# A change to a kernel

A Trainium2 kernel in Tile for eight cores. Each change is traced through the code before it is run; then its result is given, and at the end why.

## The inputs

From the reference program:

~~~python
D_MODEL = 1024
BATCH = 1
SEQ = 1024
DEPTH = 1
N_HEADS_A = 16
N_KV_A = 2
HEAD_DIM_A = 64
GROUP_A = N_HEADS_A // N_KV_A
CMP_BLOCK = 32
CMP_STRIDE = 16
CMP_HIDDEN = 128
SEL_BLOCK = 64
SEL_TOPK = 16
WINDOW = 512
Q_BLOCK = 128
N_HEADS_R = 4
KEY_DIM_R = 128
VAL_DIM_R = 256
RET_CHUNK = 128
D_FF = ((8 * D_MODEL + 767) // 768) * 256
ROPE_THETA = 10000.0
EPS = 1e-6
NEG = -1e30
BIG = 1e9
W_Q_A = N_HEADS_A * HEAD_DIM_A
W_KV_A = 3 * 2 * N_KV_A * HEAD_DIM_A
W_G_A = 3 * N_HEADS_A
W_Q_R = N_HEADS_R * KEY_DIM_R
W_K_R = N_HEADS_R * KEY_DIM_R
W_V_R = N_HEADS_R * VAL_DIM_R
W_G_R = N_HEADS_R * VAL_DIM_R
W_MERGE = 2 * D_MODEL
IN_WIDTHS = (W_Q_A, W_KV_A, W_G_A, W_Q_R, W_K_R, W_V_R, W_G_R, W_MERGE)
IN_SPLITS = tuple(int(v) for v in np.cumsum(IN_WIDTHS)[:-1])
N_IN = sum(IN_WIDTHS)
kernel_name = "nsa_retention_gated_hybrid_block"
_drawn_inputs = setup_float32
def setup_float32(seed: int = 0) -> dict:
    key = jax.random.key(0)
    ks = jax.random.split(key, 20)
    f32 = jnp.float32
    L = DEPTH
    nrm = lambda k, shape, s: jax.random.normal(k, shape, f32) * s
    gain = lambda k: 1.0 + 0.1 * jax.random.normal(k, (L, D_MODEL), f32)
    cmp_in = CMP_BLOCK * HEAD_DIM_A
    return {
        "x": jax.random.normal(ks[0], (BATCH, SEQ, D_MODEL), f32),
        "g_pre_mix": gain(ks[1]),
        "w_in": nrm(ks[2], (L, D_MODEL, N_IN), D_MODEL ** -0.5),
        "cmp_pos_k": nrm(ks[3], (L, CMP_BLOCK, HEAD_DIM_A), 0.1),
        "cmp_w1_k": nrm(ks[4], (L, cmp_in, CMP_HIDDEN), cmp_in ** -0.5),
        "cmp_w2_k": nrm(ks[5], (L, CMP_HIDDEN, HEAD_DIM_A), CMP_HIDDEN ** -0.5),
        "cmp_pos_v": nrm(ks[6], (L, CMP_BLOCK, HEAD_DIM_A), 0.1),
        "cmp_w1_v": nrm(ks[7], (L, cmp_in, CMP_HIDDEN), cmp_in ** -0.5),
        "cmp_w2_v": nrm(ks[8], (L, CMP_HIDDEN, HEAD_DIM_A), CMP_HIDDEN ** -0.5),
        "w_branch_a": nrm(ks[9], (L, N_HEADS_A * HEAD_DIM_A, D_MODEL), (N_HEADS_A * HEAD_DIM_A) ** -0.5),
        "w_branch_b": nrm(ks[10], (L, N_HEADS_R * VAL_DIM_R, D_MODEL), (N_HEADS_R * VAL_DIM_R) ** -0.5),
        "w_out": nrm(ks[11], (L, D_MODEL, D_MODEL), D_MODEL ** -0.5),
        "g_post_mix": gain(ks[12]),
        "g_pre_ffn": gain(ks[13]),
        "w_ffn_gate": nrm(ks[14], (L, D_MODEL, D_FF), D_MODEL ** -0.5),
        "w_ffn_up": nrm(ks[15], (L, D_MODEL, D_FF), D_MODEL ** -0.5),
        "w_ffn_down": nrm(ks[16], (L, D_FF, D_MODEL), D_FF ** -0.5),
        "g_post_ffn": gain(ks[17]),
    }
def setup_float32(seed=0):
    import zlib
    import numpy as np
    out = dict(_drawn_inputs(seed))
    spreads = {}
    factors = {'cmp_pos_k': 8.0}
    for name, (base, spread) in spreads.items():
        noise = np.random.default_rng([zlib.crc32(name.encode()), seed]).standard_normal(out[name].shape)
        drawn = base * np.exp(spread * noise) if base else spread * noise
        out[name] = __import__('jax').numpy.asarray(drawn.astype(out[name].dtype))
    for name, factor in factors.items():
        out[name] = (out[name] * factor).astype(out[name].dtype)
    return out
def setup_inputs():
    return {k: jnp.asarray(v).astype(jnp.bfloat16) for k, v in setup_float32(0).items()}
~~~

## The kernel

This version passes the check below.

~~~python
from contextlib import ExitStack
import numpy as np
import ml_dtypes
import concourse.bass as bass
import concourse.tile as tile
from concourse.kernels.custom_comms.operand import DstId, remote_transfer
from concourse.libnrt import PhysicalAddress, get_dma_mask_from_physical, logical_to_physical_core_id
from concourse import mybir
BF = mybir.dt.bfloat16
F32 = mybir.dt.float32
ACT = mybir.ActivationFunctionType
ALU = mybir.AluOpType
AX = mybir.AxisListType
GROUPS = [list(range(8))]
NPBF = ml_dtypes.bfloat16
S = 1024
D = 1024
P = 128
KT = 8
NT = 8
DFF = 2816
FT = DFF // P
HT = FT // 2
EPS = 1e-6
NEG = -1e30
O_KV = 1024
O_GA = O_KV + 768
O_QR = O_GA + 48
O_KR = O_QR + 512
O_VR = O_KR + 512
O_GR = O_VR + 1024
O_M = O_GR + 1024
def input_shard_spec():
    return {}
def _tables():
    pos = np.arange(S, dtype=np.float64)
    def rope(d):
        half = d // 2
        inv = (10000.0 ** (-np.arange(half, dtype=np.float64) * 2.0 / d))
        ang = (pos[None, :] * inv[:, None])
        c, s = np.cos(ang), np.sin(ang)
        return np.concatenate([c, c], 0), np.concatenate([s, s], 0)
    c64, s64 = rope(64)
    c128, s128 = rope(128)
    cs = np.stack([
        np.concatenate([c64, c64], 0),
        np.concatenate([s64, s64], 0),
        c128, s128], 1)
    def rot_t(d):
        half = d // 2
        r = np.zeros((d, d))
        for i in range(half):
            r[i, i + half] = -1.0
            r[i + half, i] = 1.0
        return r.T
    r64 = np.zeros((P, P))
    r64[:64, :64] = rot_t(64)
    r64[64:, 64:] = rot_t(64)
    kk = np.arange(P)[:, None]
    qq = np.arange(P)[None, :]
    m_diag_q = np.where(qq.T.reshape(-1, 1) >= kk.reshape(1, -1), 0.0, NEG)
    m_edge_k = np.where(kk > qq, 0.0, NEG)
    m_edge_q = m_edge_k.T
    mats = np.concatenate([
        np.eye(P), r64, rot_t(128),
        m_diag_q, m_edge_q], 1)
    n = np.arange(64)
    t = np.arange(S)
    valid = (n[None, :] * 16 + 31 <= t[:, None]) & (n[None, :] < 63)
    mc = np.where(valid, 0.0, NEG)
    mcq = mc.reshape(NT, P, 64).transpose(1, 0, 2)
    mcq = np.concatenate([mcq, np.broadcast_to(m_edge_q[:, None], (P, NT, P))], 2).reshape(P, NT * 192)
    mck = np.full((P, NT, P), NEG)
    mck[:64] = mc.T.reshape(64, NT, P)
    mck = mck.reshape(P, NT * P)
    i = np.arange(P, dtype=np.float64)
    rt = np.zeros((8, P, 5 * P + 3), np.float32)
    sc = 128.0 ** -0.5
    for c in range(8):
        h = c // 2
        lg = np.log1p(-(2.0 ** (-5.0 - h)))
        diff = i[None, :] - i[:, None]
        dec = np.where(diff >= 0, np.exp(lg * np.maximum(diff, 0)), 0.0)
        rt[c, :, 0:P] = dec * sc
        rt[c, :, P:2 * P] = np.exp(lg * (diff + P)) * sc
        rt[c, :, 2 * P:3 * P] = dec * sc
        rt[c, :, 3 * P:5 * P] = (np.exp(lg * (np.arange(2 * P) + 1.0)) * sc)[None, :]
        rt[c, :, 5 * P] = np.exp(lg * (2 * P - 1.0 - i))
        rt[c, :, 5 * P + 1] = np.exp(lg * (P - 1.0 - i))
        rt[c, :, 5 * P + 2] = np.exp(lg * 2 * P)
    return (cs.astype(NPBF), mats.astype(NPBF),
            np.concatenate([mcq, mck], 1).astype(NPBF), rt)
def kernel(tc, ins, outs):
    nc = tc.nc
    cs_np, mats_np, mc_np, rt_np = _tables()
    d_cs = nc.inline_tensor(cs_np, name="t_rope")
    d_mats = nc.inline_tensor(mats_np, name="t_mats")
    d_mc = nc.inline_tensor(mc_np, name="t_cmask")
    d_rt = nc.inline_tensor(rt_np, name="t_ret")
    x = ins["x"][0]
    w_in = ins["w_in"][0].rearrange("(k p) c -> p k c", p=P)
    pid = nc.sync.partition_id()
    grp = nc.sync.snap(pid // 4)
    tg = nc.sync.snap(pid % 4)
    half = nc.sync.snap(pid % 2)
    with ExitStack() as es:
        ENG = mybir.EngineType
        es.enter_context(tc.manual_schedule(engines={ENG.PE, ENG.DVE, ENG.Activation, ENG.Pool}))
        con = es.enter_context(tc.sbuf_pool(name="con", bufs=1))
        wp = es.enter_context(tc.sbuf_pool(name="wp", bufs=5))
        sm = es.enter_context(tc.sbuf_pool(name="sm", bufs=4))
        ps2 = es.enter_context(tc.psum_pool(name="ps2", bufs=3))
        psa = es.enter_context(tc.psum_pool(name="psa", bufs=1))
        psb = es.enter_context(tc.psum_pool(name="psb", bufs=1))
        turn = []
        def mm(shape, dt, name):
            turn.append(0)
            return (psa if len(turn) % 2 else psb).tile(shape, dt, name=name, tag="mm")
        aes = ExitStack()
        fes = ExitStack()
        tc.swap_default_side()
        at = aes.enter_context(tc.sbuf_pool(name="at", bufs=1))
        tmp = aes.enter_context(tc.sbuf_pool(name="atmp", bufs=2))
        fr = fes.enter_context(tc.sbuf_pool(name="fr", bufs=1))
        ftm = fes.enter_context(tc.sbuf_pool(name="ftm", bufs=2))
        tc.swap_default_side()
        nhalf = con.tile([P, 1], F32, name="nhalf")
        nc.gpsimd.memset(nhalf[:], -0.5)
        x2 = []
        for t in range(2):
            xt = fr.tile([P, D], BF, name="x2_%d" % t)
            nc.sync.dma_start(out=xt[:], in_=x[bass.ds(tg * 256 + t * P, P), :])
            x2.append(xt)
        mats = con.tile([P, 5 * P], BF, name="mats")
        nc.scalar.dma_start(out=mats[:], in_=d_mats[:, :])
        ident = mats[:, 0:P]
        r64 = mats[:, P:2 * P]
        r128 = mats[:, 2 * P:3 * P]
        mdq = mats[:, 3 * P:4 * P]
        meq = mats[:, 4 * P:5 * P]
        gn = con.tile([16, P], BF, name="gn")
        nc.scalar.dma_start(out=gn[0:8, :], in_=ins["g_pre_mix"][0].rearrange("(k p) -> k p", p=P))
        nc.scalar.dma_start(out=gn[8:16, :], in_=ins["g_pre_ffn"][0].rearrange("(k p) -> k p", p=P))
        pn = at.tile([32, 2, 64], BF, name="pn")
        nc.scalar.dma_start(out=pn[:, 0, :], in_=ins["cmp_pos_k"][0])
        nc.scalar.dma_start(out=pn[:, 1, :], in_=ins["cmp_pos_v"][0])
        cw2 = at.tile([P, 2, 64], BF, name="cw2")
        nc.scalar.dma_start(out=cw2[:, 0, :], in_=ins["cmp_w2_k"][0])
        nc.scalar.dma_start(out=cw2[:, 1, :], in_=ins["cmp_w2_v"][0])
        def wcol(off, n):
            return w_in[:, :, bass.ds(off, n)]
        kvo = [O_KV + j * 128 + grp * 64 for j in range(6)]
        c0 = wp.tile([P, 8, 1024], BF, name="wch")
        for dst, off, n in ((768, kvo[3], 64), (832, kvo[5], 64), (896, O_GA + grp * 24, 24), (0, kvo[0], 64), (64, kvo[1], 64),
                            (128, kvo[2], 64), (192, kvo[4], 64), (256, grp * 512, 512)):
            nc.sync.dma_start(out=c0[:, :, dst:dst + n], in_=wcol(off, n))
        cs = fr.tile([P, 4, 256], BF, name="cs")
        nc.sync.dma_start(out=cs[:], in_=d_cs[:, :, bass.ds(tg * 256, 256)])
        stream = []
        def load(out, in_):
            d = nc.sync.dma_start(out=out, in_=in_)
            if len(stream) >= 4:
                tc.add_manual_dep(d.ins, stream[-4].ins.name, mybir.DependencyInfo(mybir.DependencyClass.Sync, mybir.DependencyReason.DATA), reason="short DMA queue")
            stream.append(d)
        def wload(pool, src):
            t = pool.tile([P, 8, 1024], BF, name="wch")
            for k in range(src.shape[1]):
                load(t[:, k, 0:src.shape[2]], src[:, k, :])
            return t
        c1 = wp.tile([P, 8, 1024], BF, name="wch")
        def load_qk(dst, off):
            for k in (0, 4):
                load(c1[:, k:k + 4, dst:dst + 256], w_in[:, k:k + 4, bass.ds(off, 256)])
        load_qk(0, O_QR + grp * 256)
        cw1 = fr.tile([P, 32, P], BF, name="cw1")
        for n, lo in (("cmp_w1_k", 0), ("cmp_w1_v", 64)):
            for l in (0, 8, 16, 24):
                load(cw1[lo:lo + 64, l:l + 8], ins[n][0][l * 64:(l + 8) * 64].rearrange("(l d) h -> d l h", d=64))
        load_qk(256, O_KR + grp * 256)
        mcm = at.tile([P, NT * 192 + NT * P], BF, name="mcm")
        load(mcm[:], d_mc[:, :])
        mcq = mcm[:, 0:NT * 192]
        mck = mcm[:, NT * 192:]
        for k in (0, 2, 4, 6):
            load(c1[:, k:k + 2, 512:1024], w_in[:, k:k + 2, bass.ds(O_VR + grp * 512, 512)])
        xown = con.tile([P, D], BF, name="xown")
        load(xown[:], x[bass.ds(tg * 256 + grp * P, P), :])
        rt = con.tile([P, 5 * P + 3], F32, name="rt")
        load(rt[:], d_rt[bass.ds(pid, 1), :, :].rearrange("a p f -> (a p) f"))
        pg = mm([P, 16], BF, "pg")
        nc.tensor.transpose(pg[:], gn[:], ident[0:16, 0:16])
        gpre = con.tile([P, 16], F32, name="gpre")
        nc.vector.tensor_copy(gpre[:], pg[:])
        warm = mm([P, 512], F32, "warm")
        def warm_up(n):
            for _ in range(n):
                nc.tensor.matmul(warm[:], ident, mats[:, 0:512], start=True, stop=True)
        warm_up(7)
        ks_a = at.tile([P, S], BF, name="ks_a")
        kw_a = at.tile([P, S], BF, name="kw_a")
        kcm_a = at.tile([P, P], BF, name="kcm_a")
        kcmh = at.tile([P, 64], BF, name="kcmh")
        vc_n = at.tile([P, 65], BF, name="vc_n")
        kvs = fr.tile([P, 772], BF, name="kvs")
        for b, t in ((0, kcm_a), (1, ks_a), (2, kw_a)):
            nc.gpsimd.memset(t[:, :] if b == 0 else t[64:128, :], 0.0)
            idc = at.tile([P, 1], F32, name="idc%d" % b)
            nc.vector.tensor_copy(idc[:], ident[:, 64 + b:65 + b])
            nc.vector.tensor_scalar_add(out=t[64:67, :], in0=t[64:67, :], scalar1=idc[64:67, :])
        nc.gpsimd.memset(kvs[:, 512:772], 1.0)
        nc.gpsimd.memset(kcmh[:], 0.0)
        nc.gpsimd.memset(vc_n[:], 0.0)
        nc.gpsimd.memset(vc_n[0:64, 64:65], 1.0)
        h2 = fr.tile([P, KT, 256], BF, name="h2")
        qsnd = fr.tile([P, 4, 256], BF, name="qsnd")
        rsnd = fr.tile([P, 2, 512], BF, name="rsnd")
        vsnd = fr.tile([P, 4, 2, 134], BF, name="vsnd")
        kvr = at.tile([P, 4, 772], BF, name="kvr")
        qT = at.tile([P, S], BF, name="qT")
        rrv = at.tile([P, 4, 512], BF, name="rrv")
        vrv = at.tile([P, 4, 268], BF, name="vrv")
        ces = ExitStack()
        cc = ces.enter_context(tc.collective(replica_groups=GROUPS, shared_outs=[kvr[:], qT[:], rrv[:], vrv[:]], sems=4))
        passed = cc.remote_sem_update_broadcast(cc.sems[3]).ins
        def to_group(n, pieces, outs_):
            for arm in tc.SwitchCoreId([ENG.Pool]):
                rank = arm.logical % 8
                me = arm.pa.phys
                sends = []
                for m in range(4):
                    to = logical_to_physical_core_id(arm.logical - rank + rank // 4 * 4 + m, arm.node_id_4, trn_type="TRN2")
                    free = get_dma_mask_from_physical(me, to)
                    pa = PhysicalAddress.from_phys(to)
                    ps = pieces(m, rank % 4)
                    w = 4 // len(ps)
                    for q, (dst, src) in enumerate(ps):
                        mask = sum(1 << e for e in range(4 * m + q * w, 4 * m + (q + 1) * w))
                        assert mask & free == mask
                        sends.append(remote_transfer(dst_ids=[DstId(rid=pa.rid, pnc=pa.pnc)], dma_engine_mask=mask, remote_sem=cc.sems[n].sem, src=src, dst=dst))
                cc.remote_dma_fused(sends)
            cc.wait_inc(cc.sems[n], 16, acquire=outs_)
        def rms_r(src, junk):
            ss = sm.tile([P, 1], F32, name="ss")
            nc.scalar.activation(out=junk, in_=src, func=ACT.Square, accum_out=ss[:])
            r = sm.tile([P, 1], F32, name="r")
            nc.vector.tensor_scalar(out=r[:], in0=ss[:], scalar1=1.0 / D, scalar2=EPS, op0=ALU.mult, op1=ALU.add)
            r2 = sm.tile([P, 1], F32, name="r2")
            nc.gpsimd.tensor_tensor(out=r2[:], in0=r[:], in1=nhalf[:], op=ALU.pow)
            return r2
        def norm_t(xs, dst, gcol, pt):
            for k in range(KT):
                nc.tensor.transpose(pt[:, k, :], xs[:, k * P:(k + 1) * P], ident)
            nc.vector.tensor_tensor(out=dst, in0=pt[:], in1=gcol.unsqueeze(2).to_broadcast([P, KT, P]), op=ALU.mult)
        rr = [rms_r(x2[t][:], h2[:, 4 * t:4 * t + 4, :].rearrange("p a b -> p (a b)")) for t in range(2)]
        for t in range(2):
            nc.vector.tensor_scalar_mul(out=x2[t][:], in0=x2[t][:], scalar1=rr[t][:])
        for t in range(2):
            norm_t(x2[t], h2[:, :, t * P:(t + 1) * P], gpre[:, 0:8], mm([P, KT, P], BF, "pt"))
            if t == 0:
                warm_up(2)
        def pair(w, col, scale):
            pz = ps2.tile([P, 2, 256], F32, name="pz", tag="sp")
            for u in range(2):
                for k in range(KT):
                    nc.tensor.matmul(pz[:, u, :], w[:, k, col + u * P:col + (u + 1) * P], h2[:, k, :], start=(k == 0), stop=(k == KT - 1))
            zb = ftm.tile([P, 2, 256], BF, name="zb")
            nc.scalar.mul(out=zb[:], in_=pz[:], mul=scale)
            return zb
        def rope(zb, tbl, rot):
            pr = mm([P, 2, 256], F32, "pr")
            nc.tensor.matmul(pr[:], rot, zb[:], start=True, stop=True)
            t1 = ftm.tile([P, 2, 256], BF, name="t1")
            nc.vector.tensor_mul(t1[:], zb[:], cs[:, 2 * tbl, :].unsqueeze(1).to_broadcast([P, 2, 256]))
            t2 = ftm.tile([P, 2, 256], BF, name="t2")
            nc.vector.tensor_mul(t2[:], pr[:], cs[:, 2 * tbl + 1, :].unsqueeze(1).to_broadcast([P, 2, 256]))
            return t1, t2
        def q_out(j, zb):
            t1, t2 = rope(zb, 0, r64)
            nc.vector.tensor_add(qsnd[:, 2 * j:2 * j + 2, :], t1[:], t2[:])
        def r_out(j, zb):
            t1, t2 = rope(zb, 1, r128)
            nc.vector.tensor_add(rsnd[:, :, j * 256:(j + 1) * 256], t1[:], t2[:])
        def v_out(t):
            pz = ps2.tile([P, 512], F32, name="pzv", tag="sp")
            for k in range(KT):
                nc.tensor.matmul(pz[:], h2[:, k, t * P:(t + 1) * P], c1[:, k, 512:1024], start=(k == 0), stop=(k == KT - 1))
            nc.scalar.copy(out=vsnd[:, :, t, 0:128], in_=pz[:].rearrange("p (s c) -> p s c", s=4))
        def kv_nat(t):
            pz = ps2.tile([P, 152], F32, name="pzn", tag="sp")
            for k in range(KT):
                nc.tensor.matmul(pz[:], h2[:, k, t * P:(t + 1) * P], c0[:, k, 768:920], start=(k == 0), stop=(k == KT - 1))
            nc.vector.tensor_copy(kvs[:, 512 + t * 130:512 + (t + 1) * 130].rearrange("p (o d) -> p o d", o=2)[:, :, 0:64], pz[:, 0:128].rearrange("p (o d) -> p o d", o=2))
            th = ftm.tile([P, 24], F32, name="thga")
            nc.scalar.activation(out=th[:], in_=pz[:, 128:152], func=ACT.Tanh, scale=0.5)
            nc.vector.tensor_scalar(out=vsnd[:, :, t, 128:134], in0=th[:].rearrange("p (s c) -> p s c", s=4), scalar1=0.5, scalar2=0.5, op0=ALU.mult, op1=ALU.add)
        kv_nat(0)
        zkv = pair(c0, 0, 1.0)
        kv_nat(1)
        t1, t2 = rope(zkv, 0, r64)
        nc.scalar.copy(out=kvs[64:128, 0:256], in_=zkv[64:128, 0, :])
        nc.vector.tensor_add(kvs[0:64, 0:256], t1[0:64, 0, :], t2[0:64, 0, :])
        nc.vector.tensor_add(kvs[:, 256:512], t1[:, 1, :], t2[:, 1, :])
        to_group(0, lambda m, s_: [(kvr[:, s_, :], kvs[:])], [kvr[:]])
        zq0 = pair(c0, 256, 0.125)
        zq1 = pair(c0, 512, 0.125)
        q_out(0, zq0)
        q_out(1, zq1)
        to_group(1, lambda m, s_: [(qT[:, s_ * 256:(s_ + 1) * 256], qsnd[:, m, :])], [qT[:]])
        zr0 = pair(c1, 0, 1.0)
        pp = mm([P, 32], BF, "pp")
        nc.tensor.transpose(pp[:], pn[:].rearrange("l a d -> l (a d)"), ident[0:32, 0:32])
        posT = at.tile([P, 32], BF, name="posT")
        nc.vector.tensor_copy(posT[:], pp[:])
        pbz = [mm([P, 1], F32, "pbz%d" % a) for a in range(2)]
        for l in range(32):
            for a in range(2):
                lo = 64 * a
                nc.tensor.matmul(pbz[a][:], cw1[lo:lo + 64, l, :], posT[lo:lo + 64, l:l + 1], start=(l == 0), stop=(l == 31))
        hb = at.tile([P, 2], F32, name="hb")
        for a in range(2):
            nc.vector.tensor_copy(hb[:, a:a + 1], pbz[a][:])
        def v4(t):
            return t.rearrange("p (a b) -> p a b", a=4)
        kcT = fr.tile([P, 64, 16], BF, name="kcT")
        ksh = at.tile([P, S], BF, name="ksh")
        kwh = at.tile([P, S], BF, name="kwh")
        qa = at.tile([P, 2, S], BF, name="qa")
        nc.gpsimd.memset(qa[64:128, :, :], 0.0)
        nc.vector.tensor_copy(v4(kcT[:].rearrange("p n m -> p (n m)")), kvr[:, :, 0:256])
        nc.vector.tensor_copy(v4(ks_a[0:64, :]), kvr[0:64, :, 256:512])
        nc.vector.tensor_copy(v4(ksh[64:128, :]), kvr[0:64, :, 256:512])
        ph = [mm([P, 63], F32, "ph%d" % a) for a in range(2)]
        for l in range(32):
            for a in range(2):
                lo = 64 * a
                src = kcT[lo:lo + 64, 0:63, l] if l < 16 else kcT[lo:lo + 64, 1:64, l - 16]
                nc.tensor.matmul(ph[a][:], cw1[lo:lo + 64, l, :], src, start=(l == 0), stop=(l == 31))
        zr1 = pair(c1, 256, 1.0)
        hx = at.tile([P, 2, 63], F32, name="hx")
        for a in range(2):
            nc.vector.tensor_scalar_add(out=hx[:, a, :], in0=ph[a][:], scalar1=hb[:, a:a + 1])
        hq = at.tile([P, 2, 63], F32, name="hq")
        nc.vector.tensor_mul(hq[:], hx[:], hx[:])
        nc.vector.tensor_scalar(out=hq[:], in0=hq[:], scalar1=0.044715, scalar2=1.0, op0=ALU.mult, op1=ALU.add)
        nc.vector.tensor_mul(hq[:], hq[:], hx[:])
        hth = at.tile([P, 2, 63], F32, name="hth")
        nc.scalar.activation(out=hth[:], in_=hq[:], func=ACT.Tanh, scale=float(np.sqrt(2.0 / np.pi)))
        nc.vector.tensor_copy(v4(kw_a[0:64, :]), kvr[64:128, :, 256:512])
        hid = at.tile([P, 2, 63], BF, name="hid")
        nc.vector.scalar_tensor_tensor(out=hid[:], in0=hth[:], scalar=1.0, in1=hx[:], op0=ALU.add, op1=ALU.mult)
        pk = mm([64, 63], F32, "pk")
        nc.tensor.matmul(pk[:], cw2[:, 0, :], hid[:, 0, :], start=True, stop=True)
        pk2 = mm([63, 64], F32, "pk2")
        nc.tensor.matmul(pk2[:], hid[:, 1, :], cw2[:, 1, :], start=True, stop=True)
        nc.vector.tensor_copy(v4(kwh[64:128, :]), kvr[64:128, :, 256:512])
        nc.vector.tensor_scalar_mul(out=kcm_a[0:64, 0:63], in0=pk[:], scalar1=0.5)
        nc.vector.tensor_scalar_mul(out=kcmh[64:128, 0:63], in0=pk[:], scalar1=0.5)
        nc.vector.tensor_scalar_mul(out=vc_n[0:63, 0:64], in0=pk2[:], scalar1=0.5)
        for h in range(2):
            nc.vector.tensor_copy(qa[0:64, h, :], qT[64 * h:64 * h + 64, :])
        hTo = con.tile([P, KT, P], BF, name="hTo")
        rsend = con.tile([P, NT, P], BF, name="rsend")
        ysend = con.tile([P, NT, P], BF, name="ysend")
        R = at.tile([P, P], F32, name="R")
        Rb = at.tile([P, P], BF, name="Rb")
        def rest_v1():
            v_out(1)
            to_group(2, lambda m, s_: [(rrv[:, s_, :], rsnd[:, m // 2, :]), (vrv[:, s_, :], vsnd[:, m].rearrange("p t f -> p (t f)"))], [rrv[:], vrv[:]])
            cc.wait_inc(cc.sems[3], passed.remote_sem_inc(), acquire=[vrv[:]])
            ces.close()
        own = []
        def own_stats():
            own.append(rms_r(xown[:], x2[0][:]))
        def own_norm():
            nc.vector.tensor_scalar_mul(out=x2[0][:], in0=xown[:], scalar1=own[0][:])
            norm_t(x2[0], hTo[:], gpre[:, 0:8], ps2.tile([P, KT, P], BF, name="pto", tag="sp"))
        extras = [lambda: r_out(0, zr0), lambda: v_out(0), lambda: r_out(1, zr1), rest_v1, own_norm]
        def slot(i):
            return 4 * (i % 2) + i // 2
        def rows(name):
            return ins[name][0].rearrange("(k p) c -> p k c", p=P)
        ret_t = {}
        def retention_a(t):
            qr_t, kr_t = rrv[:, t, 0:256], rrv[:, t, 256:512]
            ra = psa.tile([P, 4, P], F32, name="ra", tag="mm")
            pkt = ra[:, 3, :].bitcast(BF).rearrange("p (a b) -> p a b", a=2)
            nc.tensor.matmul(ra[:, 0:2, :], kr_t[:, 0:P], qr_t, start=True, stop=True)
            nc.tensor.matmul(ra[:, 2, :], kr_t[:, P:256], qr_t[:, P:256], start=True, stop=True)
            if t < 3:
                for u in range(2):
                    nc.tensor.transpose(pkt[:, u, :], kr_t[:, u * P:(u + 1) * P], ident)
            inn = tmp.tile([P, 3, P], BF, name="inn")
            nc.vector.tensor_mul(inn[:], ra[:, 0:3, :], rt[:, 0:3 * P].rearrange("p (a b) -> p a b", a=3))
            qs = kn = None
            if t > 0:
                qs = tmp.tile([P, 2, P], BF, name="qs")
                nc.gpsimd.tensor_tensor(out=qs[:].rearrange("p a b -> p (a b)"), in0=qr_t, in1=rt[:, 3 * P:5 * P], op=ALU.mult)
            if t < 3:
                kn = tmp.tile([P, 2, P], BF, name="kn")
                for u in range(2):
                    nc.scalar.activation(out=kn[:, u, :], in_=pkt[:, u, :], func=ACT.Copy, scale=rt[:, 5 * P + u:5 * P + u + 1])
            ret_t[t] = (inn, qs, kn)
        def retention_b(t):
            inn, qs, kn = ret_t.pop(t)
            v0, v1 = vrv[:, t, 0:P], vrv[:, t, 134:134 + P]
            rb = psa.tile([P, 3, P], F32, name="rb", tag="mm")
            pu = rb[:, 2, :]
            nc.tensor.matmul(rb[:, 0, :], inn[:, 0, :], v0, start=True, stop=(t == 0))
            if t > 0:
                nc.tensor.matmul(rb[:, 0, :], qs[:, 0, :], Rb[:], start=False, stop=True)
            nc.tensor.matmul(rb[:, 1, :], inn[:, 1, :], v0, start=True, stop=False)
            nc.tensor.matmul(rb[:, 1, :], inn[:, 2, :], v1, start=False, stop=(t == 0))
            if t > 0:
                nc.tensor.matmul(rb[:, 1, :], qs[:, 1, :], Rb[:], start=False, stop=True)
            if t < 3:
                nc.tensor.matmul(pu, kn[:, 0, :], v0, start=True, stop=False)
                nc.tensor.matmul(pu, kn[:, 1, :], v1, start=False, stop=True)
            nc.scalar.copy(out=rsend[:].rearrange("p (u t) d -> p u t d", u=2)[:, :, t, :], in_=rb[:, 0:2, :])
            if t < 3:
                if t == 0:
                    nc.vector.tensor_copy(R[:], pu)
                else:
                    nc.vector.scalar_tensor_tensor(out=R[:], in0=R[:], scalar=rt[:, 5 * P + 2:5 * P + 3], in1=pu, op0=ALU.mult, op1=ALU.add)
                nc.scalar.copy(out=Rb[:], in_=R[:])
        nms = []
        for b in range(2):
            nm = at.tile([P, 2, 67], BF, name="nm%d" % b)
            nc.gpsimd.memset(nm[:], 0.0)
            nms.append(nm)
        def j_first(i):
            return max(0, i - 4)
        def max_pass(i):
            qsl = slice(i * P, (i + 1) * P)
            W = (i + 1) * P
            j0 = j_first(i)
            nm = nms[i % 2]
            pmx = tmp.tile([P, 2, 4], F32, name="pmx")
            segs = []
            for u, c in enumerate(range(0, W, 512)):
                n = min(512, W - c)
                o = nm[:, :, 65:66] if W <= 512 else pmx[:, :, u:u + 1]
                segs.append([(ks_a, ksh, c, n, mdq if c + n == W else None, n - P, o)])
            cmp_seg = (kcm_a, kcmh, 0, 64, mcq[:, i * 192:i * 192 + (192 if i > j0 + 3 else 64)], 0, nm[:, :, 64:65])
            if i - j0 == 4:
                segs.append([(kw_a, kwh, (j0 + 1) * P, 512, mdq, 384, pmx[:, :, 2:3])])
                segs.append([cmp_seg, (kw_a, kwh, j0 * P, P, True, 0, pmx[:, :, 3:4])])
            else:
                segs.append([(kw_a, kwh, 0, W, mdq, W - P, nm[:, :, 66:67])])
                segs.append([cmp_seg])
            def step(seg):
                ps = ps2.tile([P, 2, 512], F32, name="smx", tag="sp")
                b = 0
                for ka, kh, c, n, mk, mo, o in seg:
                    if mk is not None and mk is not True:
                        mw = mk.shape[1]
                        for h in range(2):
                            nc.tensor.matmul(ps[:, h, b + mo:b + mo + mw], ident, mk, start=True, stop=False, skip_group_check=True)
                    nc.tensor.matmul(ps[:, 0, b:b + n], qT[0:64, qsl], ka[0:64, c:c + n], start=(mk is None), stop=True, skip_group_check=True)
                    nc.tensor.matmul(ps[:, 1, b:b + n], qT[64:128, qsl], kh[64:128, c:c + n], start=(mk is None), stop=True, skip_group_check=True)
                    b += n
                b = 0
                for ka, kh, c, n, mk, mo, o in seg:
                    nc.vector.tensor_reduce(out=o, in_=ps[:, :, b:b + n], axis=AX.X, op=ALU.max, negate=True)
                    b += n
            def combine():
                if W > 512:
                    nc.vector.tensor_tensor(out=nm[:, :, 65:67], in0=pmx[:, :, 0::2], in1=pmx[:, :, 1::2], op=ALU.min)
                if i == 0:
                    nc.vector.tensor_scalar_min(out=nm[:, :, 64:65], in0=nm[:, :, 64:65], scalar1=1e29)
            def put():
                pm = psa.tile([67, 2, P], BF, name="pm", tag="mm")
                for h in range(2):
                    nc.tensor.transpose(pm[:, h, :], nm[:, h, :], ident)
                nc.scalar.copy(out=qa[64:67, :, qsl], in_=pm[64:67, :, :])
            return [lambda sg_=sg_: step(sg_) for sg_ in segs] + [combine, put]
        pts = {}
        def scores(i):
            qsl = slice(i * P, (i + 1) * P)
            j0 = j_first(i)
            tiles = [(kw_a, i, 1), (ks_a, i, 1), (kcm_a, 0, 3)]
            tiles += [(kw_a, j, 2 if j == i - 4 else 0) for j in range(j0, i)]
            tiles += [(ks_a, j, 0) for j in range(i)]
            pt_all = tmp.tile([P, 14, 2, P], BF, name="pt_all")
            pts[i] = pt_all, [[u for u, t in enumerate(tiles) if t[0] is ka] for ka in (kcm_a, ks_a, kw_a)], tiles
            def step(g0):
                gr_ = tiles[g0:g0 + 4]
                st = ps2.tile([P, 4, 2, P], F32, name="st", tag="sp")
                for u, (ka, j, mk) in enumerate(gr_):
                    nc.tensor.matmul(st[:, u], ka[:, j * P:(j + 1) * P], qa[:, :, qsl], start=True, stop=(mk != 3))
                    if mk == 3:
                        nc.tensor.matmul(st[:, u], ident, mck[:, qsl].unsqueeze(1).to_broadcast([P, 2, P]), start=False, stop=True)
                nc.scalar.activation(out=pt_all[:, g0:g0 + len(gr_)], in_=st[:, 0:len(gr_)], func=ACT.Exp)
                for u, (ka, j, mk) in enumerate(gr_):
                    v = pt_all[:, g0 + u]
                    if mk == 1:
                        nc.gpsimd.affine_select(out=v, in_=v, compare_op=ALU.is_ge, fill=0.0, base=0, pattern=[[0, 2], [1, P]], channel_multiplier=-1)
                    elif mk == 2:
                        nc.gpsimd.affine_select(out=v, in_=v, compare_op=ALU.is_gt, fill=0.0, base=0, pattern=[[0, 2], [-1, P]], channel_multiplier=1)
            return [lambda g0=g0: step(g0) for g0 in range(0, len(tiles), 4)]
        def values(i):
            pt_all, us, tiles = pts.pop(i)
            po = psb.tile([P, 3, 2, 65], F32, name="pov", tag="mm")
            for b in (0, 2, 1):
                for h in range(2):
                    for u in us[b]:
                        j = tiles[u][1]
                        v = vc_n[:] if b == 0 else kvr[:, j // 2, 447 + b * 65 + (j % 2) * 130:512 + b * 65 + (j % 2) * 130]
                        nc.tensor.matmul(po[:, b, h, :], pt_all[:, u, h, :], v, start=(u == us[b][0]), stop=(u == us[b][-1]))
            if i == 0:
                keep = at.tile([P, 3, 2, 65], F32, name="keep")
                nc.scalar.copy(out=keep[:], in_=po[:])
                po = keep
            pos[i] = po
        pos = {}
        def weigh(i):
            po = pos.pop(i)
            sm6 = sm.tile([P, 3, 2], F32, name="sm6")
            nc.vector.tensor_scalar_max(out=sm6[:], in0=po[:, :, :, 64], scalar1=1e-30)
            rc6 = sm.tile([P, 3, 2], F32, name="rc6")
            nc.vector.reciprocal(rc6[:], sm6[:])
            sc6 = sm.tile([P, 3, 2], F32, name="sc6")
            nc.vector.tensor_mul(sc6[:], rc6[:], vrv[:, i // 2, (i % 2) * 134 + 128:(i % 2) * 134 + 134].rearrange("p (h b) -> p b h", b=3))
            yv = tmp.tile([P, 6, 64], BF, name="yv")
            nc.vector.tensor_tensor(out=yv[:], in0=po[:].rearrange("p b h d -> p (b h) d")[:, :, 0:64],
                                    in1=sc6[:].rearrange("p b h -> p (b h)").unsqueeze(2).to_broadcast([P, 6, 64]), op=ALU.mult)
            yvs[i] = yv
        yvs = {}
        def y_out(i):
            yv = yvs.pop(i)
            py = psa.tile([P, P], F32, name="py", tag="mm")
            for b in range(3):
                nc.tensor.matmul(py[:], yv[:, 2 * b:2 * b + 2, :].rearrange("p h d -> p (h d)"), ident, start=(b == 0), stop=(b == 2))
            nc.scalar.copy(out=ysend[:, slot(i), :], in_=py[:])
        thm = con.tile([P, 16, P], BF, name="thm")
        sg = con.tile([P, D], BF, name="sg")
        def merge_gate(j):
            pz = ps2.tile([P, 2, P], F32, name="pm4", tag="sp")
            for u in range(2):
                f = j * 2 + u
                for k in range(KT):
                    nc.tensor.matmul(pz[:, u, :], wm[f // 8][:, k, (f % 8) * P:(f % 8 + 1) * P], hTo[:, k, :], start=(k == 0), stop=(k == KT - 1))
            nc.scalar.activation(out=thm[:, j * 2:(j + 1) * 2, :], in_=pz[:], func=ACT.Tanh, scale=0.5)
        def ret_gate(h):
            pz = ps2.tile([P, 256], F32, name="pgr", tag="sp")
            for k in range(KT):
                nc.tensor.matmul(pz[:], hTo[:, k, :], wgr[:, k, h * 256:(h + 1) * 256], start=(k == 0), stop=(k == KT - 1))
            th = tmp.tile([P, 256], BF, name="th")
            nc.scalar.activation(out=th[:], in_=pz[:], func=ACT.Tanh, scale=0.5)
            nc.vector.scalar_tensor_tensor(out=sg[:, h * 256:(h + 1) * 256], in0=th[:], scalar=1.0, in1=pz[:], op0=ALU.add, op1=ALU.mult)
        ret_all = con.tile([P, 8, P], BF, name="ret_all")
        yaT = con.tile([P, 8, P], BF, name="yaT")
        yr = con.tile([P, D], BF, name="yr")
        yrT = con.tile([P, KT, P], BF, name="yrT")
        ret_n = []
        def ret_stats():
            for h in range(4):
                rv = ret_all[:, 2 * h:2 * h + 2, :].rearrange("p a b -> p (a b)")
                st6 = sm.tile([P, 6], F32, name="st6")
                nc.vector.bn_stats(st6[:], rv)
                mv = sm.tile([P, 2], F32, name="mv")
                nc.vector.bn_aggr(mv[:], st6[:])
                rs = sm.tile([P, 1], F32, name="rs")
                nc.vector.tensor_scalar(out=rs[:], in0=mv[:, 1:2], scalar1=EPS, scalar2=4.0, op0=ALU.add, op1=ALU.mult)
                rs2 = sm.tile([P, 1], F32, name="rs2")
                nc.gpsimd.tensor_tensor(out=rs2[:], in0=rs[:], in1=nhalf[:], op=ALU.pow)
                ret_n.append((rv, mv, rs2))
        def ret_gated(h):
            rv, mv, rs2 = ret_n[h]
            rn = tmp.tile([P, 256], BF, name="rn")
            nc.vector.tensor_scalar(out=rn[:], in0=rv, scalar1=mv[:, 0:1], scalar2=rs2[:], op0=ALU.subtract, op1=ALU.mult)
            nc.vector.tensor_mul(yr[:, h * 256:(h + 1) * 256], rn[:], sg[:, h * 256:(h + 1) * 256])
        def yr_t():
            ptr = ps2.tile([P, KT, P], BF, name="ptr", tag="sp")
            for k in range(KT):
                nc.tensor.transpose(ptr[:, k, :], yr[:, k * P:(k + 1) * P], ident)
            nc.scalar.copy(out=yrT[:], in_=ptr[:])
        segs = max_pass(0)
        segs[0]()
        extras.pop(0)()
        segs[1]()
        segs[2]()
        extras.pop(0)()
        segs[3]()
        own_stats()
        segs[4]()
        fill = list(extras)
        for i in range(NT):
            a_, b_ = scores(i), (max_pass(i + 1) if i + 1 < NT else [None, None])
            combine, put = b_[-2:]
            b_ = b_[:-2]
            todo = []
            if 2 <= i <= 5:
                todo += [lambda: retention_a(i - 2), lambda: retention_b(i - 2)]
            if i == 2:
                weigh(0)
                todo.insert(0, lambda: y_out(0))
            if i > 1:
                todo.append(lambda: y_out(i - 1))
            for n in range(max(len(a_), len(b_))):
                if n < len(b_):
                    b_[n]()
                if n < len(a_):
                    a_[n]()
                if todo:
                    todo.pop(0)()
                if fill and (n == 1 or i < 2 and n > 0):
                    fill.pop(0)()
                if i == 7 and n == 0:
                    cc2.wait_inc(cc2.sems[0], a2a_inc, acquire=[ret_all[:]])
                    ret_stats()
                if i == 7 and n > 1:
                    ret_gated(2 * n - 4)
                    ret_gated(2 * n - 3)
            if put:
                combine()
                put()
            while todo:
                todo.pop(0)()
            if fill and i != 1:
                fill.pop(0)()
            if i == 1:
                while fill:
                    fill.pop(0)()
            values(i)
            if i:
                weigh(i)
            if i == 1:
                fes.close()
                wp2 = es.enter_context(tc.sbuf_pool(name="wp2", bufs=2, reuse_waits="tile"))
                wgr = wload(wp, w_in[:, :, O_GR:O_GR + 1024])
                wm = [wload(wp, w_in[:, :, O_M + j * 1024:O_M + (j + 1) * 1024]) for j in range(2)]
                wb = wload(wp, rows("w_branch_b"))
                wa = wload(wp, rows("w_branch_a"))
                up_d, gate_d, down_d = rows("w_ffn_up"), rows("w_ffn_gate"), rows("w_ffn_down")
                fcol = half * (HT * P)
                wgu0 = [wload(wp2, d[:, :, bass.ds(fcol, 1024)]) for d in (gate_d, up_d)]
                fill = [lambda h=h: ret_gate(h) for h in range(4)] + [lambda j=j: merge_gate(j) for j in range(8)]
            if i == 3:
                cc2 = ces.enter_context(tc.collective(replica_groups=GROUPS, shared_outs=[ret_all[:], yaT[:]], sems=2))
                def a2b(n, out, in_):
                    return cc2.remote_dma_broadcast_einops(out, in_, remote_sem=cc2.sems[n], rearrange="R p S f -> S p R f")
            if i == 5:
                a2a_inc = a2b(0, ret_all[:], rsend[:])
        for f in fill:
            f()
        y_out(NT - 1)
        cc2.wait_inc(cc2.sems[1], a2b(1, yaT[:], ysend[:]), acquire=[yaT[:]])
        yr_t()
        ces.close()
        wo = wload(wp, rows("w_out"))
        wgu1 = wp.tile([P, 8, 1024], BF, name="wch")
        for n, d in enumerate((gate_d, up_d)):
            for k in (0, 4):
                load(wgu1[:, k:k + 4, n * 384:n * 384 + 384], d[:, k:k + 4, bass.ds(fcol + 1024, 384)])
        wd = [wload(wp, down_d[:, bass.ds(half * HT, 8), :])]
        aes.close()
        tmp = es.enter_context(tc.sbuf_pool(name="tmp2", bufs=2, reuse_waits="tile"))
        con = es.enter_context(tc.sbuf_pool(name="back", bufs=1, reuse_waits="tile"))
        gpm = con.tile([P, D], BF, name="gpm")
        load(gpm[:], ins["g_post_mix"][0:1, :].to_broadcast([P, D]))
        gpf = con.tile([P, D], BF, name="gpf")
        load(gpf[:], ins["g_post_ffn"][0:1, :].to_broadcast([P, D]))
        mixT = con.tile([P, KT, P], BF, name="mixT")
        mb = con.tile([P, KT, P], F32, name="mb")
        def branch(w, src, j, gate0, dst):
            pb_ = ps2.tile([P, 4, P], F32, name="pb_", tag="sp")
            for u in range(4):
                f = j * 4 + u
                for k in range(KT):
                    nc.tensor.matmul(pb_[:, u, :], w[:, k, f * P:(f + 1) * P], src[:, k, :], start=(k == 0), stop=(k == KT - 1))
            nc.vector.scalar_tensor_tensor(out=dst, in0=thm[:, gate0 + j * 4:gate0 + j * 4 + 4, :], scalar=1.0, in1=pb_[:], op0=ALU.add, op1=ALU.mult)
        for j in range(2):
            branch(wb, yrT, j, 8, mb[:, j * 4:j * 4 + 4, :])
        wd.append(wload(wp, down_d[:, bass.ds(half * HT + 8, HT - 8), :]))
        for j in range(2):
            ma = tmp.tile([P, 4, P], F32, name="ma")
            branch(wa, yaT, j, 0, ma[:])
            nc.vector.tensor_add(mixT[:, j * 4:j * 4 + 4, :], ma[:], mb[:, j * 4:j * 4 + 4, :])
        def rms_halves(hs, scale, eps):
            ss = sm.tile([P, 2], F32, name="ss2")
            for n, h_ in enumerate(hs):
                junk = tmp.tile([P, 512], BF, name="junk")
                nc.scalar.activation(out=junk[:], in_=h_, func=ACT.Square, accum_out=ss[:, n:n + 1])
            r0 = sm.tile([P, 1], F32, name="r0")
            nc.vector.tensor_scalar(out=r0[:], in0=ss[:, 0:1], scalar1=scale, scalar2=eps, op0=ALU.mult, op1=ALU.add)
            r1 = sm.tile([P, 1], F32, name="r1")
            nc.vector.scalar_tensor_tensor(out=r1[:], in0=ss[:, 1:2], scalar=scale, in1=r0[:], op0=ALU.mult, op1=ALU.add)
            r = sm.tile([P, 1], F32, name="rr")
            nc.gpsimd.tensor_tensor(out=r[:], in0=r1[:], in1=nhalf[:], op=ALU.pow)
            return r
        def post(pz, gb, res, dst):
            r = rms_halves(pz, 1.0 / D, 4 * EPS)
            t0 = tmp.tile([P, 512], BF, name="t0")
            nc.vector.scalar_tensor_tensor(out=t0[:], in0=pz[0], scalar=r[:], in1=gb[:, 0:512], op0=ALU.mult, op1=ALU.mult)
            u1 = tmp.tile([P, 512], BF, name="u1")
            nc.scalar.activation(out=u1[:], in_=pz[1], func=ACT.Copy, scale=r[:])
            nc.vector.tensor_add(dst[:, 0:512], t0[:], res[:, 0:512])
            t1 = tmp.tile([P, 512], BF, name="tt1")
            nc.vector.tensor_mul(t1[:], u1[:], gb[:, 512:1024])
            nc.vector.tensor_add(dst[:, 512:1024], t1[:], res[:, 512:1024])
        pmx = [psa.tile([P, 512], F32, name="pmx0", tag="mm"), psb.tile([P, 512], F32, name="pmx1", tag="mm")]
        for hf in range(2):
            for k in range(KT):
                nc.tensor.matmul(pmx[hf][:], mixT[:, k, :], wo[:, k, hf * 512:(hf + 1) * 512], start=(k == 0), stop=(k == KT - 1))
        x1 = con.tile([P, D], BF, name="x1")
        post([p[:] for p in pmx], gpm, xown, x1)
        hT2 = [con.tile([P, KT + 1, P], BF, name="hT_own"), con.tile([P, KT + 1, P], BF, name="hT_oth")]
        fT2 = [con.tile([P, HT, P], BF, name="fT%d" % n) for n in range(2)]
        psnd = con.tile([P, D], BF, name="psnd")
        prcv = con.tile([P, D], BF, name="prcv")
        xg = [con.tile([P, 2, D], BF, name="xg%d" % n) for n in range(4)]
        ces = ExitStack()
        cc3 = ces.enter_context(tc.collective(replica_groups=GROUPS, shared_outs=[hT2[1][:], prcv[:]] + [t[:] for t in xg], sems=6))
        def to_partner(n, out, in_):
            for arm in tc.SwitchCoreId([mybir.EngineType.Pool], n=128):
                me = arm.pa.phys
                to = PhysicalAddress.from_phys(me ^ 1)
                cc3.remote_dma(out, in_, remote_sem=cc3.sems[n], pid=to.pnc, routing_id=to.rid, dma_engine_mask=get_dma_mask_from_physical(me, me ^ 1))
            cc3.wait_inc(cc3.sems[n], 16, acquire=[out])
        pth = [ps2.tile([P, 4, P], BF, name="pth%d" % n, tag="sp") for n in range(2)]
        for k in range(KT):
            nc.tensor.transpose(pth[k // 4][:, k % 4, :], x1[:, k * P:(k + 1) * P], ident)
        nc.vector.tensor_tensor(out=hT2[0][:, 0:4, :], in0=pth[0][:], in1=gpre[:, 8:12].unsqueeze(2).to_broadcast([P, 4, P]), op=ALU.mult)
        nc.vector.tensor_tensor(out=hT2[0][:, 4:8, :], in0=pth[1][:], in1=gpre[:, 12:16].unsqueeze(2).to_broadcast([P, 4, P]), op=ALU.mult)
        r2 = rms_halves([x1[:, 0:512], x1[:, 512:1024]], 1.0 / D, EPS)
        diag = con.tile([P, P], BF, name="diag")
        nc.vector.tensor_scalar_mul(out=diag[:], in0=ident, scalar1=r2[:])
        ones = con.tile([P, P], BF, name="ones")
        nc.gpsimd.memset(ones[:], 1.0)
        def factor():
            pr2 = psa.tile([P, P], F32, name="pr2", tag="mm")
            nc.tensor.matmul(pr2[:], ones[:], diag[:], start=True, stop=True)
            nc.scalar.copy(out=hT2[0][:, KT, :], in_=pr2[:])
            to_partner(0, hT2[1][:], hT2[0][:])
        def gate_up(n, f0, cnt, between=None):
            pgu = ps2.tile([P, 2, 4, P], F32, name="pgu", tag="sp")
            for a in range(2):
                for u in range(cnt):
                    f = f0 + u
                    for k in range(KT):
                        w = wgu0[a][:, k, f * P:(f + 1) * P] if f < 8 else wgu1[:, k, a * 384 + (f - 8) * P:a * 384 + (f - 7) * P]
                        nc.tensor.matmul(pgu[:, a, u, :], w, hT2[n][:, k, :], start=(k == 0), stop=(k == KT - 1))
                if between is not None:
                    between()
                    between = None
            rb = hT2[n][:, KT:KT + 1, :].to_broadcast([P, cnt, P])
            gs = tmp.tile([P, 2, 4, P], BF, name="gs")
            for a in range(2):
                nc.vector.tensor_tensor(out=gs[:, a, 0:cnt], in0=pgu[:, a, 0:cnt], in1=rb, op=ALU.mult)
            th = tmp.tile([P, 4, P], BF, name="thf")
            nc.scalar.activation(out=th[:, 0:cnt], in_=gs[:, 0, 0:cnt], func=ACT.Tanh, scale=0.5)
            gu = tmp.tile([P, 4, P], BF, name="gu")
            nc.vector.tensor_mul(gu[:, 0:cnt], gs[:, 0, 0:cnt], gs[:, 1, 0:cnt])
            nc.vector.scalar_tensor_tensor(out=fT2[n][:, f0:f0 + cnt, :], in0=th[:, 0:cnt], scalar=1.0, in1=gu[:, 0:cnt], op0=ALU.add, op1=ALU.mult)
        def down(n, extra=None):
            pf = [psa.tile([P, 512], F32, name="pf0", tag="mm"), psb.tile([P, 512], F32, name="pf1", tag="mm")]
            for hf in range(2):
                hs = slice(hf * 512, (hf + 1) * 512)
                for k in range(HT):
                    w = wd[0][:, k, hs] if k < 8 else wd[1][:, k - 8, hs]
                    nc.tensor.matmul(pf[hf][:], fT2[n][:, k, :], w, start=(k == 0), stop=(k == HT - 1 and extra is None))
                if extra is not None:
                    nc.tensor.matmul(pf[hf][:], ident, extra[:, hs], start=False, stop=True)
            return pf
        gate_up(0, 0, 4, factor)
        gate_up(1, 0, 4)
        gate_up(1, 4, 4)
        gate_up(1, 8, 3)
        gate_up(0, 4, 4)
        pf = down(1)
        nc.scalar.copy(out=psnd[:, 0:512], in_=pf[0][:])
        nc.vector.tensor_copy(psnd[:, 512:1024], pf[1][:])
        to_partner(1, prcv[:], psnd[:])
        gate_up(0, 8, 3)
        pf = down(0, prcv)
        xo = con.tile([P, D], BF, name="xo")
        post([p[:] for p in pf], gpf, x1, xo)
        for arm in tc.SwitchCoreId([ENG.Pool]):
            me, rank = arm.pa.phys, arm.logical % 8
            def phys(r):
                return logical_to_physical_core_id(arm.logical - rank + r, arm.node_id_4, trn_type="TRN2")
            if rank:
                to = PhysicalAddress.from_phys(phys(0))
                cc3.remote_dma(xg[rank // 2][:, rank % 2, :], xo[:], remote_sem=cc3.sems[2 + rank // 2], pid=to.pnc, routing_id=to.rid, dma_engine_mask=get_dma_mask_from_physical(me, phys(0)))
            else:
                for g_ in range(4):
                    inc = sum(get_dma_mask_from_physical(phys(r), me).bit_count() for r in (2 * g_, 2 * g_ + 1) if r)
                    cc3.wait_inc(cc3.sems[2 + g_], inc, acquire=[xg[g_][:]])
        ces.close()
        ov = outs[0][0].rearrange("(t p) f -> p t f", p=P)
        with tc.If(pid == 0):
            nc.sync.dma_start(out=ov[:, 0, :], in_=xo[:])
            nc.sync.dma_start(out=ov[:, 2, :], in_=xg[0][:, 1, :])
            for g_ in range(1, 4):
                t0 = (4 * g_) % 8 + g_ // 2
                nc.sync.dma_start(out=ov[:, t0:t0 + 3:2, :], in_=xg[g_][:])
~~~

## The check

Each version is built for the chip and then run in the instruction-level simulator with its race detector on. The run must end, and the outputs must be finite and agree with the reference within bounds. A version can fail by a data race, a semaphore race, a deadlock, NaN or inf, wrong values, a read of memory that it has not written, or a refusal by the build. The simulator fills memory that was never written with NaN and refuses most reads of bytes that still belong to an earlier tile. Tile gives a tile its slot at its first write; tiles of one tag take their slots in the order in which the code first writes them, while other ready work may be reordered; a deadlock over slots is found when the kernel is built.

## Change 1, to the kernel above

~~~diff
--- before.py
+++ after.py
@@ -506,23 +506,28 @@
                         j = tiles[u][1]
                         v = vc_n[:] if b == 0 else kvr[:, j // 2, 447 + b * 65 + (j % 2) * 130:512 + b * 65 + (j % 2) * 130]
                         nc.tensor.matmul(po[:, b, h, :], pt_all[:, u, h, :], v, start=(u == us[b][0]), stop=(u == us[b][-1]))
-            if i == 0:
-                keep = at.tile([P, 3, 2, 65], F32, name="keep")
+            if i < NT - 1:
+                keep = at.tile([P, 3, 2, 65], F32, name="keep%d" % (i % 2))
                 nc.scalar.copy(out=keep[:], in_=po[:])
                 po = keep
             pos[i] = po
         pos = {}
         def weigh(i):
             po = pos.pop(i)
+            eng = nc.vector if i == NT - 1 else nc.gpsimd
             sm6 = sm.tile([P, 3, 2], F32, name="sm6")
-            nc.vector.tensor_scalar_max(out=sm6[:], in0=po[:, :, :, 64], scalar1=1e-30)
-            rc6 = sm.tile([P, 3, 2], F32, name="rc6")
-            nc.vector.reciprocal(rc6[:], sm6[:])
+            eng.tensor_scalar_max(out=sm6[:], in0=po[:, :, :, 64], scalar1=1e-30)
             sc6 = sm.tile([P, 3, 2], F32, name="sc6")
-            nc.vector.tensor_mul(sc6[:], rc6[:], vrv[:, i // 2, (i % 2) * 134 + 128:(i % 2) * 134 + 134].rearrange("p (h b) -> p b h", b=3))
+            gates = vrv[:, i // 2, (i % 2) * 134 + 128:(i % 2) * 134 + 134].rearrange("p (h b) -> p b h", b=3)
+            if i == NT - 1:
+                rc6 = sm.tile([P, 3, 2], F32, name="rc6")
+                nc.vector.reciprocal(rc6[:], sm6[:])
+                nc.vector.tensor_mul(sc6[:], rc6[:], gates)
+            else:
+                nc.gpsimd.tensor_tensor(out=sc6[:], in0=gates, in1=sm6[:], op=ALU.divide)
             yv = tmp.tile([P, 6, 64], BF, name="yv")
-            nc.vector.tensor_tensor(out=yv[:], in0=po[:].rearrange("p b h d -> p (b h) d")[:, :, 0:64],
-                                    in1=sc6[:].rearrange("p b h -> p (b h)").unsqueeze(2).to_broadcast([P, 6, 64]), op=ALU.mult)
+            eng.tensor_tensor(out=yv[:], in0=po[:].rearrange("p b h d -> p (b h) d")[:, :, 0:64],
+                              in1=sc6[:].rearrange("p b h -> p (b h)").unsqueeze(2).to_broadcast([P, 6, 64]), op=ALU.mult)
             yvs[i] = yv
         yvs = {}
         def y_out(i):
@@ -588,22 +593,24 @@
             a_, b_ = scores(i), (max_pass(i + 1) if i + 1 < NT else [None, None])
             combine, put = b_[-2:]
             b_ = b_[:-2]
-            todo = []
-            if 2 <= i <= 5:
-                todo += [lambda: retention_a(i - 2), lambda: retention_b(i - 2)]
+            lag = max(0, len(b_) - len(a_))
             if i == 2:
                 weigh(0)
-                todo.insert(0, lambda: y_out(0))
             if i > 1:
-                todo.append(lambda: y_out(i - 1))
+                weigh(i - 1)
+            ret = 2 <= i <= 5
             for n in range(max(len(a_), len(b_))):
                 if n < len(b_):
                     b_[n]()
-                if n < len(a_):
-                    a_[n]()
-                if todo:
-                    todo.pop(0)()
-                if fill and (n == 1 or i < 2 and n > 0):
+                if n == 0 and ret:
+                    retention_a(i - 2)
+                if n >= lag:
+                    a_[n - lag]()
+                if n == 1 and ret:
+                    if fill:
+                        fill.pop(0)()
+                    retention_b(i - 2)
+                elif fill and (n == 1 or i < 2 and n > 0):
                     fill.pop(0)()
                 if i == 7 and n == 0:
                     cc2.wait_inc(cc2.sems[0], a2a_inc, acquire=[ret_all[:]])
@@ -613,16 +620,19 @@
                     ret_gated(2 * n - 3)
             if put:
                 combine()
-                put()
-            while todo:
-                todo.pop(0)()
+            if i == 2:
+                y_out(0)
+            if i > 1:
+                y_out(i - 1)
             if fill and i != 1:
                 fill.pop(0)()
             if i == 1:
                 while fill:
                     fill.pop(0)()
+            if put:
+                put()
             values(i)
-            if i:
+            if i == 7:
                 weigh(i)
             if i == 1:
                 fes.close()
~~~

### Trace

1. Hunks in order.
 - `values`: every `i < NT - 1` now copies `po` (tag "mm" in `psb`, one bank) into `keep0` or `keep1`, SBUF [P,3,2,65] F32 in `at`, bufs=1.
 - `weigh`: for i<7 all three operations run on GpSimd, with one `ALU.divide` replacing reciprocal and multiply. i=7 stays on VectorE. Tags `sm6`, `sc6`, `rc6`, `yv`.
 - Loop head: `todo` goes. `lag` appears. `weigh(0)` stays at i=2, and `weigh(i - 1)` is added for i>1.
 - Loop body: `retention_a` at n=0, `a_[n - lag]`, `retention_b` at n=1 after one `fill` entry.
 - Tail: `y_out(0)` and `y_out(i - 1)` come after `combine`, `put` moves to just before `values(i)`, and `weigh(i)` remains only for i=7.

2. Index arithmetic. `tiles` holds 3 + min(i,4) + i entries: 3, 5, 7, 9, 11, 12, 13, 14, so `len(a_)` is 1, 2, 2, 3, 3, 3, 4, 4. `max_pass(i+1)` gives 3 steps up to block 3 and 4 steps for blocks 4 to 7, so `len(b_)` is 3, 3, 3, 4, 4, 4, 4, 0.
 - `lag` is 2, 1, 1, 1, 1, 1, 0, 0. At i=0 only n=2 runs `a_[0]`. At i=3, n=1..3 runs a_[0..2]. At i=6 and i=7 the lag is 0 and there are four trips.
 - No index leaves the list and no step is skipped. The trip count always reaches 2, so both retention halves run for i=2..5.

3. Does `fill` still drain in time? At i=0 it holds `r_out(1)`, `rest_v1`, `own_norm`: n=1 takes the first, n=2 the second, the tail the third. At i=1 it is empty until twelve gates are set at the end.
 - For i=2..5 the new branch pops one at n=1 and the tail pops one. For i=6, 7 the `elif` and the tail do the same. Twelve pops in all, as before.
 - `ret_gate(0..3)` finish by i=3, and `sg` is read at i=7. `rest_v1` at i=0 acquires `rrv` and `vrv` before retention or `weigh` first reads them at i=2.

4. Every `weigh` and `y_out` once? i=2 runs weigh(0), weigh(1), then y_out(0), y_out(1). i=3 runs weigh(2), y_out(2). i=7 runs weigh(6), y_out(6), values(7), weigh(7), and the final line runs y_out(7). `pos` and `yvs` are filled before each `pop`. `slot(0..7)` of `ysend` are all written before `a2b(1, ...)`.

5. Can a `keep` tile be overwritten, or its slot deadlock? The names give two tags with one slot each; names act as tags here, as `nm%d` in the same one-slot pool already needs two live tiles.
 - keep0 holds i=0 until weigh(0) at the head of i=2, and values(2) writes it at the tail of i=2. keep1 holds i=1 until weigh(1) at i=2, and is rewritten at i=3.
 - Last reuse: keep0 for i=6, after weigh(4) at i=5. Each old reader is coded before the new first write, so the ScalarE copy waits only for earlier Pool work. No cycle.

6. `yv` has two slots in `atmp`. At i=2, yv(0) and yv(1) fill both. yv(2) at i=3 waits for the y_out(0) matmuls, coded at the tail of i=2. Pool waits for TensorE work that needs only those yv tiles and a free `psa` bank.
 - `psa` at i=2: ra, rb, py, py, pm. Each is evacuated by DVE or ScalarE before the next needs the bank. In `retention_a`, `pkt` shares the `ra` bank, and its readers come before `rb` in the code. This ring closes cleanly.

7. `put` moved: who needs `qa[64:67]` of block i+1? Only `scores(i+1)`, in the next iteration. `put` still follows `combine`, which follows all reductions into `nm`. `nms[(i+1) % 2]` is next written at iteration i+2, after this transpose. The ones filled between touch neither `nm` nor `qa`.

8. Is GpSimd allowed these operands? The Trainium skill's PSUM page says GpSimd cannot access PSUM. For i<7, `po = keep` is SBUF, while i=7 keeps PSUM and takes `nc.vector`; both conditions use the same bound.
 - `gates` is bf16 SBUF [P,3,2] with steps 1 and 3, `sm6` is fp32 [P,3,2]. Mixed bf16 and fp32 on this engine already occurs in `qs`.
 - `yv` takes [P,6,64] from `keep` and a stride-0 broadcast of `sc6`: shapes match. Pool `tensor_tensor` already runs with `pow`; for `divide` the Trainium skill does not say. That remains a small build risk.

9. Order between Pool instructions. The skill's GPSIMD page warns that a Pool instruction reading partitions another core wrote needs a wait. Here `sm6`, `sc6`, `yv` stay in the same partitions elementwise, so each core reads only its own 16. The ScalarE copy into `keep` to the Pool reads, and Pool to TensorE, are cross-engine edges that Tile tracks on the tiles.

10. Values. gates / max(sum, 1e-30) equals the old product apart from rounding. An empty compressed row has sum 0 and numerators 0: the quotient is at most 1e30, finite in fp32, and times 0 gives 0. `keep` is filled by one full copy of [3,2,65], and each of the six groups in `po` has a nonempty `us[b]`, so nothing unwritten is read.

11. Space. One `keep` is 1560 bytes, padded to 1568, so growth is 1568 bytes per partition. Before `fes.close()`: con 26752, wp 81920, sm 1792, at 39392, atmp 21568, fr 28288, ftm 6336, in all 206048 against about 212992. After `fes.close()`, wp2's 32768 replaces 34624. With `at` open it fits, with about 6,800 to spare.

12. Collectives. At i=7 Pool runs weigh(6) and the affine selects, then `cc2.wait_inc`. The matching `a2b(0, ...)` is issued at the tail of i=5 on every core, after retention_b(3) at n=1 of i=5 has written `rsend`. Sends precede waits on each Pool, and the added Pool work depends on nothing remote beyond what was already acquired. No semaphore count changes.

13. Remaining TensorE order: `values(i)` needs `psb` free, which the ScalarE copy at i-1 provides earlier than the old DVE read. `values(7)` leaves `po` in `psb` until weigh(7), and `down` and `pmx1` come much later.

14. Weighing. No certain fault appears. The riskiest new access is the Pool read of `keep0`/`keep1` two iterations apart, closed by `weigh(i - 1)` standing before `values(i)` under `name="keep%d" % (i % 2)`, with `weigh(0)` at i=2 for the odd one out. The residue is the `divide` form on GpSimd at build time. The forecast is a pass.

Verdict before the run: it passes the check (chance of passing: 87 in 100).

### Result

The version was refused by the build.

~~~text
AssertionError: tensor_tensor on nc.gpsimd: divide with in0 dt.bfloat16, in1 dt.float32 and out dt.float32 has no Pool-engine datapath: with a floating-point out the Pool engine runs only pow, or add, subtract and mult on floating-point inputs (neuron-cc: NCC_IBIR766 "the Pool engine only supports pow/add/subtract/mult for float TensorTensor", or NCC_IXCG966 / NCC_IXCG083 when in0 is a 32- or 64-bit integer); use nc.vector.tensor_tensor
~~~

## Trying a fix

Step 8 flagged `divide` on GpSimd, and step 14 kept it as a build risk. In `weigh`, `gates` is the bfloat16 `in0`, `sm6` the float32 `in1`, `sc6` the float32 `out`; with a floating-point out, a Pool `tensor_tensor` accepts only pow, or add, subtract and mult on floating-point inputs. The quotient needs pow by -1, then mult, both on Pool.

~~~diff
--- before.py
+++ after.py
@@ -127,4 +127,6 @@
         nhalf = con.tile([P, 1], F32, name="nhalf")
         nc.gpsimd.memset(nhalf[:], -0.5)
+        neg1 = con.tile([P, 3, 2], F32, name="neg1")
+        nc.gpsimd.memset(neg1[:], -1.0)
         x2 = []
         for t in range(2):
@@ -525,5 +527,6 @@
                 nc.vector.tensor_mul(sc6[:], rc6[:], gates)
             else:
-                nc.gpsimd.tensor_tensor(out=sc6[:], in0=gates, in1=sm6[:], op=ALU.divide)
+                nc.gpsimd.tensor_tensor(out=sc6[:], in0=sm6[:], in1=neg1[:], op=ALU.pow)
+                nc.gpsimd.tensor_tensor(out=sc6[:], in0=gates, in1=sc6[:], op=ALU.mult)
             yv = tmp.tile([P, 6, 64], BF, name="yv")
             eng.tensor_tensor(out=yv[:], in0=po[:].rearrange("p b h d -> p (b h) d")[:, :, 0:64],
~~~

Both new operations are in the list the message allows. `sm6` is at least 1e-30, so its power -1 stays finite, and the in-place multiply keeps each element in its partition. `neg1` adds 24 bytes, padded to 32, against at least about 3,500 spare. The final `yv` operation is already mult. The remaining risk is a hidden refusal or race in the reordered loop that the build stop hid; none is visible, so a pass is likely. Chance of passing: 88 in 100.

The patched version passed the check.

The pass confirms that the build accepts both new Pool operations and that the simulated run found no fault in the reordered loop; the patched version was not run on a chip. The patch cures the fault: the unsupported operation is gone and the quotient keeps its meaning. It gives up the single-operation quotient for two Pool operations and a constant tile. The work stays on Pool, and no other printed line uses `ALU.divide`.

## Why change 1 failed

The rule comes from the message: on Pool, a `tensor_tensor` with a floating-point result is limited by its operation, and mixed input types are not the fault. Before the change this quotient was `nc.vector.reciprocal` followed by `nc.vector.tensor_mul`, both on VectorE, so the limit did not apply. The build refused the failing version, so no program of it exists.

The trace in hindsight. Step 8 reached the right line and let it go: "That remains a small build risk." It took the `pow` lines, and the dtype mix of `qs`, as support. Yet `qs` uses `op=ALU.mult`, so it vouches for mixed dtypes, not for another operation.

The printed code offered a clear warning: in the passing kernel every `nc.gpsimd.tensor_tensor` is `ALU.pow` or `ALU.mult`, so `divide` was the first of its kind on that engine. Step 14 then ranked the two `keep` tiles as the riskiest access instead. The patched version passed with those tiles and the reordered loop unchanged.

Step 12 also errs. It treats `cc2.wait_inc` as something Pool reaches in order ("Sends precede waits on each Pool"). By default that call executes nothing and holds no engine; this core's later uses of `ret_all` wait for the count. Its conclusion that no semaphore count changes stands.

To carry over. When a change moves float arithmetic to a GpSimd `tensor_tensor`, check the operation itself as well as dtypes and memory: with a float out the build accepts only pow, or add, subtract and mult on float inputs. A passing line with the same dtypes but another `op` proves nothing for the new one.
